# A change to a kernel

A Trainium2 kernel in raw Bass. Each change is traced through the code before it is run; then its result is given, and at the end why.

## The inputs

From the reference program:

~~~python
D_MODEL = 1024
BATCH = 1
SEQ = 256
DEPTH = 2
N_EVEN = (DEPTH + 1) // 2
N_ODD = DEPTH // 2
A_HEADS = 8
A_HEAD_DIM = 64
A_WIDTH = A_HEADS * A_HEAD_DIM
MOBA_BLOCK = 256
MOBA_TOPK = 3
Q_CHUNK = 64
ROPE_THETA = 10000.0
B_HEADS = 8
B_HEAD_K = 32
B_HEAD_V = 64
B_KEY_WIDTH = B_HEADS * B_HEAD_K
B_VAL_WIDTH = B_HEADS * B_HEAD_V
GLA_GATE_RANK = 16
GLA_GATE_NORM = 16.0
GLA_CHUNK = 64
MIX_WIDTH = A_WIDTH + B_VAL_WIDTH
EVEN_PROJ = 3 * A_WIDTH + 2 * B_KEY_WIDTH + B_VAL_WIDTH + GLA_GATE_RANK + B_VAL_WIDTH
EVEN_SPLITS = (
    A_WIDTH,
    2 * A_WIDTH,
    3 * A_WIDTH,
    3 * A_WIDTH + B_KEY_WIDTH,
    3 * A_WIDTH + 2 * B_KEY_WIDTH,
    3 * A_WIDTH + 2 * B_KEY_WIDTH + B_VAL_WIDTH,
    3 * A_WIDTH + 2 * B_KEY_WIDTH + B_VAL_WIDTH + GLA_GATE_RANK,
)
D_RNN = D_MODEL
RG_BLOCKS = 4
RG_BLOCK_W = D_RNN // RG_BLOCKS
RG_CONV = 4
LRU_C = 8.0
D_FF = 3 * D_MODEL
FFN_CONV = 3
NORM_EPS = 1e-6
NEG_INF = -1e30
_first_inputs = first_inputs
CHUNK = 64
def setup_inputs(seed=0):
    out = dict(first_inputs(seed))
    for name, value in second_inputs(seed + 1).items():
        if name != "x":
            out[name + "_2"] = value
    return out
def setup_inputs(seed=0):
    import zlib
    import numpy as np
    out = dict(_drawn_inputs(seed))
    spreads = {}
    factors = {'ffn_norm_g': 4.688,
     'od_b_a': 200.0,
     'od_b_x': 200.0,
     'ffn1_pre_2': 3.134,
     'ffn1_post_2': 4.589,
     'b_gate_2': 35.186,
     'b_pool_group_2': 8.0,
     'pool_scale_2': 10.591,
     'ffn2_pre_2': 3.468,
     'ffn2_post_2': 5.11,
     'od_conv_b': 49.92,
     'od_w_a': 39.024,
     'od_w_x': 24.424,
     'od_lambda': 35.2,
     'mix_post_2': 2.769,
     'od_w_in': 8.0,
     'od_conv_w': 8.0,
     'od_w_out': 8.0}
    for name, (base, spread) in spreads.items():
        noise = np.random.default_rng([zlib.crc32(name.encode()), seed]).standard_normal(out[name].shape)
        drawn = base * np.exp(spread * noise) if base else spread * noise
        out[name] = __import__('jax').numpy.asarray(drawn.astype(out[name].dtype))
    for name, factor in factors.items():
        out[name] = (out[name] * factor).astype(out[name].dtype)
    return out
~~~

## The kernel

This version passes the check below. Parts that the changes do not touch are left out, as marked.

~~~python
from contextlib import ExitStack
import numpy as np
import concourse.bass as bass
from concourse import mybir
from concourse.alu_op_type import AluOpType as ALU
F32 = mybir.dt.float32
F32R = mybir.dt.float32r
U32 = mybir.dt.uint32
ACT = mybir.ActivationFunctionType
AX_X = mybir.AxisListType.X
P = 128
T = 256
D = 1024
KT = D // P
EPS = 1e-6
HEADS = 8
FF1 = 3072 // P
FF2 = 2816 // P
BLOCKS = 16
RING = 4
# ... lines 21 to 26 stand in the diff
        "upB": range(6, FF2),
        "pool_in": range(1, 2),
        "mixed": range(16),
        "up0": range(5, FF1),
        "up1": range(5, FF1)}
MIXED = [("cv", 0), ("cv", 1)]
for _n in range(6):
    MIXED += [("gates", _n), ("cv", _n + 2)]
# ... lines 35 to 41 left out
LAYER = [events("upA", FF2), ("downA", 12, 7), ("bg", 4, 4), events("pool_in", 4), events("mixed", 16), ("conv_out", 4, 4), ("pool", 1, 4), ("pool_out", 4, 4),
         ("w_o", 4, 4), events("upB", FF2), ("downB", 12, 7)]
# ... lines 44 to 55 left out
SPLIT, AXBANKS = 5, (4, 5, 6, 7)
OUT_STAGES = ["ev_out", "down0", "od_out", "down1", "downA", "w_o", "downB"]
POST_STAGES = OUT_STAGES[4:]
HALF_STAGES = ["down0", "down1", "downA", "downB"]
CHUNKS = FIRST_CHUNKS + LAYERS2 * LAYER_CHUNKS
# ... lines 61 to 84 left out
PRE, ACC, GEL, HID, HB = 0, 8, 16, 20, 24
YA, PIN, GA, GP, PRE2, ACC2, UU, INV = 0, 8, 16, 24, 32, 38, 41, 44
WIN, DIFF = 16, 20
XC, GB, RR, II, TMP = 0, 8, 16, 24, 32
class Signal:
    def __init__(self, sem, per_layer=0, base=0):
        self.sem, self.per_layer, self.base = sem, per_layer, base
    def count(self, n, layer=0):
        return self.sem, self.base + n + layer * self.per_layer
    def one(self):
        return self.sem, 1
class Steps:
    def __init__(self, sem, names):
        self.sem, self.names, self.at = sem, names, 0
        assert len(set(names)) == len(names)
    def after(self, name, layer=0):
# ... lines 101 to 106 left out
class Relay:
    def __init__(self, sem, names):
        self.sem, self.names = sem, names
    def after(self, name, layer=0):
        return self.sem, self.names.index(name) + 1 + layer * len(self.names)
    def one(self):
        return self.sem, 1
class Chunk:
    def __init__(self, phase, n, layer=0):
        self.n, self.buf, self.phase, self.layer = n, n % 3, phase, layer
# ... lines 117 to 123 left out
        self.last = self.event + 1 if self.wide else self.event
def chunks(phase, count, layer=0, done=0):
# ... lines 126 to 133 left out
def program(nc, x_in, stream, par1_in, par2_in, ev_const, mask_const, mats, inv_in, out):
    with ExitStack() as ctx:
        def sb(name, shape, dt=F32):
            return ctx.enter_context(nc.sbuf_tensor(name, shape, dt))
        def sem(name):
            return ctx.enter_context(nc.semaphore(name))
# ... lines 140 to 142 left out
        x = sb("x_resid", [P, KT, T])
        xs = sb("x_split", [P, KT, 2, T], F32R)
# ... lines 145 to 154 left out
        par2all = sb("params2", [P, LAYERS2, NPAR2])
        small = sb("small", [P, 88])
        ps = ctx.enter_context(nc.psum_tensor("psum", [P, 8, 512], F32))
        IDENT, ONES, HEADONES = mat[:, 0, :], mat[:, 1, :], mat[:, 2, :]
        eps = small[:, 0:1]
        RINV = ps[:, 6, 0:T]
# ... lines 161 to 165 left out
        def S(a, n=1):
            return scr[:, a:a + n, :]
        def S1(a):
            return scr[:, a, :]
# ... lines 170 to 174 left out
        chunk_done = sem("chunk_multiplied")
        pair_taken = sem("psum_pair_taken")
        up_scaled = sem("up_pair_scaled")
        up_right = sem("up_right_halves_copied")
        const_landed = sem("const_landed")
        x_landed = sem("x_landed")
        par_landed = sem("params1_landed")
# ... lines 182 to 187 stand in the diff
                act.activation(w_hi[:, n % RING, :], raw[:, n % RAWS, :], ACT.Copy).then_inc(hi_ready, 1)
        def refill_hi(act, c):
            round_chunk(act, c.number + RING)
        def rest_chunk(dve, n):
            if n < CHUNKS:
                dve.wait_ge(hi_ready, n + 1)
                dve.tensor_tensor(w_lo[:, n % RING, :], raw[:, n % RAWS, :], w_hi[:, n % RING, :].bitcast(F32),
# ... lines 195 to 197 left out
        def tile(bank_, m):
            return ps[:, bank_, m * T:(m + 1) * T]
        def multiply(pe, c, tiles_, src, k0, nk, first, last, ready=None, blk0=0, signal=None, hooks={}):
            for k in range(nk):
                if ready is not None:
                    pe.wait_ge(*ready(k0 + k))
                for m, dst in enumerate(tiles_):
                    b = (blk0 + k * 2 + m) * P
                    opens = first and k == 0 and (m == 0 or dst is not tiles_[0] and first == "apart")
                    pe.matmul(dst, w_hi[:, c.slot, b:b + P], src[:, k0 + k, 0, :], start=opens, stop=False)
                    pe.matmul(dst, w_hi[:, c.slot, b:b + P], src[:, k0 + k, 1, :], start=False, stop=False)
                    done = pe.matmul(dst, w_lo[:, c.slot, b:b + P], src[:, k0 + k, 0, :], start=False,
                                     stop=last and k == nk - 1 and m == len(tiles_) - 1)
                if k in hooks:
                    hooks[k]()
            if signal is not None:
                done.then_inc(*signal)
        def multiply_wide(pe, c, banks, src, k0, nk, first, last, ready=None, hooks={}):
            for k in range(nk):
                if ready is not None:
                    pe.wait_ge(*ready(k0 + k))
                for m, bank_ in enumerate(banks):
# ... lines 220 to 223 left out
                for m, bank_ in enumerate(banks):
# ... lines 225 to 232 left out
        def alternating(pe, first, second, src, nk, hi, lo, k0=0):
            both = (first, second)
            for c in both:
                pe.wait_ge(pair_taken, c.event + 1)
                pe.wait_ge(lo_ready, c.number + 1)
            for k in range(nk):
                pe.wait_ge(*hi(k0 + k))
# ... lines 240 to 256 left out
        def take_scaled(dve, c, dst, tiles=2):
            dve.wait_ge(chunk_done, c.number + 1)
            if c.wide:
                dve.wait_ge(up_right, WIDE_COUNT[c.number])
                dve.tensor_tensor(dst, ps[:, c.bank:c.bank + 2, 0:T], right_halves(c),
                                  ALU.add).then_inc(pair_taken, 2)
                dve.wait_ge(*taken(c.last))
# ... lines 264 to 266 left out
            dve.tensor_tensor(dst, bank(c.bank, tiles), rinv[:, :].unsqueeze(1).to_broadcast([P, tiles, T]),
                              ALU.mult).then_inc(pair_taken, 1)
        def right_halves(c):
            return S({"pool_in": GP, "mixed": PIN}.get(c.phase, ACC) + 2 * (c.n % RING), 2)
        def copy_right(act, c):
            if c.wide:
                act.activation(right_halves(c), ps[:, c.bank:c.bank + 2, T:2 * T], ACT.Copy).then_inc(up_right, 1)
        def taken(event):
            return pair_taken, event + BANKS + 1
        def pre_tracks(name, layered=False):
            n = KT if layered else 0
            return dict(stat=Relay(sem(name + "_stat"), PRE_STEPS),
                        total=sqacc[:, 1 if layered else 0, :], eps=eps_squared if layered else eps,
                        hi=Signal(sem(name + "_hi_ready"), n), lo=Signal(sem(name + "_lo_ready"), n))
# ... lines 281 to 305 left out
        def residual_pool(pool, tr, l, gain=None):
            pool.wait_ge(*tr["unrms"].count(1, l))
            if gain is not None:
# ... lines 309 to 311 left out
                pool.wait_ge(*tr["scaled"].count(KT))
            for g in range(KT // 2):
                pool.tensor_tensor(x[:, 2 * g:2 * g + 2, :], x[:, 2 * g:2 * g + 2, :],
                                   UNRMS.unsqueeze(1).to_broadcast([P, 2, T]), ALU.mult).then_inc(*tr["resid"].one())
        def fold_dve(dve, both, at, signal):
            dve.wait_ge(*at)
            dve.tensor_tensor(both[:, 0, :], both[:, 0, :], both[:, 1, :], ALU.add).then_inc(*signal)
# ... lines 319 to 324 left out
        def rinv_pe(pe, tr, l):
            pe.wait_ge(*tr["stat"].after("inverse", l))
            for h in range(2):
                ins = pe.matmul(RINV[:, h * P:(h + 1) * P], small[:, 4 + h:5 + h].to_broadcast([P, P]), IDENT,
                                start=h == 0, stop=h == 1)
            ins.then_inc(*tr["stat"].one())
        def split_hi(act, tr, gain, k):
            act.activation(xs[:, bass.ds(k, 1), 0, :], x[:, bass.ds(k, 1), :], ACT.Copy,
                           scale=gain[:, bass.ds(k, 1)]).then_inc(*tr["hi"].one())
        def split_lo(dve, tr, gain, k, l):
            dve.wait_ge(*tr["hi"].count(k + 1, l))
            dve.scalar_tensor_tensor(out=xs[:, bass.ds(k, 1), 1, :], in0=x[:, bass.ds(k, 1), :],
                                     scalar=gain[:, bass.ds(k, 1)],
                                     in1=xs[:, bass.ds(k, 1), 0, :].bitcast(F32),
                                     op0=ALU.mult, op1=ALU.subtract).then_inc(*tr["lo"].one())
        def pre_pe(pe, phases, tr, summed, l, mean=lambda: None, mean_at=0):
            for ph, n in phases:
                done = 0
                if ph == phases[0][0]:
                    alternating(pe, Chunk(ph, 0, l), Chunk(ph, 1, l), xs, KT,
                                lambda k: tr["hi"].count(k + 1, l), lambda k: tr["lo"].count(k + 1, l))
                    c = Chunk(ph, 2, l)
                    pe.wait_ge(pair_taken, c.last + 1)
# ... lines 348 to 351 left out
        def whole_pe(pe, ph, n, l, done=0):
            for c in chunks(ph, n, l, done):
                pe.wait_ge(pair_taken, c.last + 1)
                pe.wait_ge(lo_ready, c.number + 1)
                whole(pe, c)
        def whole(pe, c, hooks={}):
            if c.wide:
                multiply_wide(pe, c, (c.bank, c.bank + 1), xs, 0, KT, True, True, hooks=hooks)
            else:
                multiply(pe, c, pair_tiles(c.bank), xs, 0, KT, True, True, signal=(chunk_done, 1), hooks=hooks)
# ... lines 362 to 396 stand in the diff
                dve.wait_ge(*tr["sq"].count(g + 1, l))
                if g > 1:
                    dve.wait_ge(*tr["acc"].count(g - 1, l))
                first = S(HB, 2) if g == 1 else sqacc[:, :, :]
                dve.tensor_tensor(sqacc[:, :, :], first, S(HB + 2 * g, 2), ALU.add)\
                   .then_inc(*tr["acc"].one())
            fold_dve(dve, sqacc, tr["acc"].count(3, l), tr["acc"].one())
            dve.wait_ge(*tr["acc"].count(4, l))
            dve.scalar_tensor_tensor(out=nxt["total"], in0=MEAN, scalar=D * EPS / P, in1=sqacc[:, 0, :],
                                     op0=ALU.mult, op1=ALU.add).then_inc(*tr["acc"].one())
        def final_act(act, tr, gain):
            for k in range(KT):
                ins = act.activation(S1(HB + k), x[:, k, :], ACT.Square, scale=gain[:, k:k + 1])
                if k % 2:
                    ins.then_inc(*tr["sq"].one())
        def final_dve(dve, tr, nxt):
            for g in range(1, KT // 2):
                dve.wait_ge(*tr["sq"].count(g + 1))
                if g > 1:
                    dve.wait_ge(*tr["acc"].count(g - 1))
                dve.tensor_tensor(S(HB, 2), S(HB, 2), S(HB + 2 * g, 2), ALU.add).then_inc(*tr["acc"].one())
            fold_dve(dve, S(HB, 2), tr["acc"].count(3), tr["acc"].one())
            dve.wait_ge(*tr["acc"].count(4))
            dve.scalar_tensor_tensor(out=nxt["total"], in0=sqacc[:, 0, :], scalar=EPS, in1=S1(HB),
# ... lines 421 to 439 stand in the diff
            tr = {k: Signal(sem(f"{name}_{k}"), n * counts[k]) for k in ("sq", "acc")}
            tr["half"] = Signal(halves_taken, 12 * n, 6 * HALF_STAGES.index(name) if name in HALF_STAGES else 0)
            for k, s_ in last_tiles.items():
                if post or k.startswith("tile6"):
                    at = OUT_STAGES.index(name) if k.startswith("tile6") else POST_STAGES.index(name)
                    tr[k] = Signal(s_, 3 * n, at)
            return tr
        def groups(phase, per, layer):
            for g in range(4):
                cs = [Chunk(phase, g * per + q, layer) for q in range(per)]
                e = E0[phase] + g * (2 if per > 1 else 1) + layer * LAYER_EVENTS
                yield g, cs, e % BANKS, e
        def out_pe(pe, phase, per, src, nk, hi, lo, l, k0=0, tr=None, post=None, done=2):
            if per == 1 and done == 2:
                alternating(pe, Chunk(phase, 0, l), Chunk(phase, 1, l), src, nk, hi, lo, k0)
            for g, cs, pair, event in groups(phase, per, l):
                if per == 1 and g < done:
                    continue
                if per > 1 and g < 3:
                    pe.wait_ge(pair_taken, event + 2)
                    for q, c in enumerate(cs):
                        pe.wait_ge(lo_ready, c.number + 1)
                        multiply_wide(pe, c, (pair, (pair + 1) % BANKS), src, 8 * q, min(8, nk - 8 * q),
                                      q == 0, q == per - 1, lo)
                    continue
                pe.wait_ge(pair_taken, event + 1)
                apart = tr is not None and g == 3
                both = [tile(pair, 0), tile(SPLIT, 0)] if apart else pair_tiles(pair)
                for q, c in enumerate(cs):
                    pe.wait_ge(lo_ready, c.number + 1)
                    n, last, first = min(8, nk - 8 * q), q == per - 1, ("apart" if apart else True) if q == 0 else False
                    if apart and last:
                        tile_by_tile(pe, c, both, src, k0 + 8 * q, n, first, lo, tr, post, l, 4 if done == 3 else 0)
                    else:
                        multiply(pe, c, both, src, k0 + 8 * q, n, first, last, lo, signal=(chunk_done, 1))
        def tile_by_tile(pe, c, both, src, k0, nk, first, ready, tr, post, l, have=0):
            for m, dst in enumerate(both):
                for k in range(have, nk):
                    pe.wait_ge(*ready(k0 + k))
                    b = (k * 2 + m) * P
                    pe.matmul(dst, w_hi[:, c.slot, b:b + P], src[:, k0 + k, 0, :],
                              start=bool(first) and k == 0, stop=False)
                    pe.matmul(dst, w_hi[:, c.slot, b:b + P], src[:, k0 + k, 1, :], start=False, stop=False)
                    done = pe.matmul(dst, w_lo[:, c.slot, b:b + P], src[:, k0 + k, 0, :], start=False,
                                     stop=k == nk - 1)
                done.then_inc(*(tr["tile6_done"].one() if m == 0 else (chunk_done, 1)))
            if post is not None:
                pe.wait_ge(*tr["acc"].count(4, l))
                if post is PN["last"]:
                    sums_pe(pe, (sqacc[:, 0, :],), True, False)
                    pe.wait_ge(*tr["sq7"].count(1, l))
                    sums_pe(pe, (sqb[:, 1, :],), False, True).then_inc(*post["stat"].one())
                    rinv_pe(pe, post, 0)
                    return
                mean_of(pe, sqacc[:, 0, :], True, False)
                pe.wait_ge(*tr["sq7"].count(1, l))
                mean_of(pe, sqb[:, 1, :], False, True).then_inc(*post["stat"].one())
                awake_pe(pe, src, AWAKE)
        def awake_pe(pe, src, n, k0=0):
            for k in range(k0, k0 + n):
                pe.matmul(ps[:, 7, :], src[:, k, 0, 0:P], src[:, k, :, :].rearrange("p a t -> p (a t)"),
                          start=True, stop=True)
        def squares_of(g, nxt):
# ... lines 503 to 509 stand in the diff
                for c in cs if g < 3 else cs[:-1]:
                    act.wait_ge(chunk_done, c.number + 1)
                    refill_hi(act, c)
                c = cs[-1]
                if g < 3:
                    act.wait_ge(*taken(event + (1 if per > 1 else 0)))
                    if nxt is not None:
                        for t in range(2):
                            split_hi(act, nxt, gain, g * 2 + t)
# ... lines 519 to 524 stand in the diff
                    split_hi(act, nxt, gain, 6)
                    act.wait_ge(*taken(event))
                    split_hi(act, nxt, gain, 7)
                    act.activation(sqb[:, :, :], x[:, 6:8, :], ACT.Square).then_inc(*tr["sq"].one())
                    refill_hi(act, c)
# ... lines 530 to 541 stand in the diff
                k = 2 * g + m
                if dst is None:
                    xg = x[:, k:k + n, :]
                    return dve.tensor_tensor(xg, src, xg, ALU.add)
                return dve.tensor_copy(S(dst + k, n), src)
            def sum_squares(g):
                if g > 1:
                    dve.wait_ge(*tr["acc"].count(g - 1, l))
                dve.wait_ge(*tr["sq"].count(g + 1, l))
                dve.tensor_tensor(sqacc[:, :, :], sqacc[:, :, :], squares_of(g, nxt), ALU.add)\
                   .then_inc(*tr["acc"].one())
            for g, cs, pair, event in groups(phase, per, l):
# ... lines 554 to 556 left out
                if g < 3 and per > 1:
                    dve.wait_ge(chunk_done, c.number + 1)
                    for m, bank_ in enumerate((pair, (pair + 1) % BANKS)):
                        evict(g, 1, m, bank(bank_, 1)).then_inc(*tr["half"].one())
                    for m, bank_ in enumerate((pair, (pair + 1) % BANKS)):
                        k = 2 * g + m
                        dve.wait_ge(*tr["half"].count(2 * g + m + 1, l))
                        to = x[:, k:k + 1, :] if dst is None else S(dst + k)
                        dve.tensor_tensor(to, tile(bank_, 1).unsqueeze(1), to, ALU.add).then_inc(pair_taken, 1)
                    refill_lo(dve, c)
                    if nxt is not None:
                        for t in range(2):
                            split_lo(dve, nxt, gain, g * 2 + t, l)
                    if g == 1 or g == 2 and nxt is not None:
                        sum_squares(g)
                    continue
                if g < 3:
                    dve.wait_ge(chunk_done, c.number + 1)
                    evict(g, 2, 0, bank(pair)).then_inc(pair_taken, 1)
                    if phase == "ev_out":
# ... lines 577 to 579 left out
                    if nxt is not None:
                        for t in range(2):
                            split_lo(dve, nxt, gain, g * 2 + t, l)
                    if g == 1 or g == 2 and nxt is not None:
                        sum_squares(g)
                    continue
                dve.wait_ge(*tr["tile6_done"].count(1, l))
                evict(3, 1, 0, bank(pair, 1)).then_inc(*tr["tile6_taken"].one())
                if nxt is None:
                    sum_squares(2)
                    fold_dve(dve, sqacc, tr["acc"].count(2, l), tr["acc"].one())
                    dve.wait_ge(*tr["sq6"].count(1, l))
                    dve.wait_ge(*tr["acc"].count(3, l))
                    dve.tensor_tensor(sqacc[:, 0, :], sqacc[:, 0, :], sqb[:, 0, :], ALU.add)\
# ... lines 594 to 602 stand in the diff
                    sum_squares(3)
                    fold_dve(dve, sqacc, tr["acc"].count(3, l), tr["acc"].one())
                    if phase != "ev_out":
                        refill_lo(dve, c)
            return c
        def summed(tr, l=0):
            return tr["acc"].count(4, l)
        def up_tracks(name, n, layered, conv):
            m = n if layered else 0
            names = ["act", "hidden", "hi", "lo"] + (["taps", "g1", "u1", "gate", "up"] if conv else [])
            return {k: Signal(sem(f"{name}_{k}_ready"), 2 * m if k == "taps" else m) for k in names}
        def scaled(c):
            if c.wide:
                return up_scaled, WIDE_COUNT[c.number]
            return taken(c.event)
        def up_act(act, phase, n, tr, func, conv, pre, l, final=None):
            def gate(c, prev):
                s = (c.n - prev) % RING
                act.wait_ge(*(tr["gate"].count(c.n + 1 - prev, l) if conv else scaled(Chunk(phase, c.n - prev, l))))
                act.activation(S1(GEL + s), S1((ACC + 2 * s + 1) if conv else (PRE + 2 * s)), func)\
                   .then_inc(*tr["act"].one())
            def hi(c, prev):
                s = (c.n - prev) % RING
                act.wait_ge(*tr["hidden"].count(c.n + 1 - prev, l))
                act.activation(hs[:, bass.ds(c.n - prev, 1), 0, :], S(HID + s), ACT.Copy)\
                   .then_inc(*tr["hi"].one())
            def hi_pair(n):
                act.wait_ge(*tr["hidden"].count(n + 2, l))
                act.activation(hs[:, n:n + 2, 0, :], S(HID + n % RING, 2), ACT.Copy).then_inc(tr["hi"].sem, 2)
            def taps(c):
                w, b = conv
                act.wait_ge(*scaled(c))
                for t in range(2):
                    col = c.n * 2 + t
                    act.activation(S1(ACC + 2 * (c.n % RING) + t), S1(PRE + 2 * (c.n % RING) + t), ACT.Identity,
                                   scale=w[:, bass.ds(col * 3 + 2, 1)], bias=b[:, bass.ds(col, 1)])\
                       .then_inc(*tr["taps"].one())
            for c in chunks(phase, n, l):
# ... lines 641 to 673 left out
        def up_dve(dve, phase, n, tr, conv, pre, l, post=None):
# ... lines 675 to 679 left out
            def lo(c, prev):
                s = (c.n - prev) % RING
                dve.wait_ge(*tr["hi"].count(c.n + 1 - prev, l))
# ... lines 683 to 685 left out
            def hidden_pair(n):
# ... lines 687 to 690 left out
                dve.tensor_tensor(S(HID + s, 2), up, S(GEL + s, 2), ALU.mult).then_inc(tr["hidden"].sem, 2)
            def lo_pair(n):
                dve.wait_ge(*tr["hi"].count(n + 2, l))
# ... lines 694 to 751 left out
        N = {n: pre_tracks(n, n in ("normA", "normM", "normB")) for n in
             ("mixnorm0", "ffnnorm0", "mixnorm1", "ffnnorm1", "normA", "normM", "normB")}
        PN = {n: post_tracks(n, n != "final") for n in ("final", "postA", "postM", "postB")}
        PN["last"] = dict(stat=Relay(sem("last_stat"), STAT_STEPS), y=Signal(sem("last_y_ready")),
                          x=Signal(sem("last_x_ready")))
        def post_b(l):
            return PN["postB"] if l + 1 < LAYERS2 else PN["last"]
        def resid_before(name, l):
            if name == "postA":
                return PN["postB"]["resid"].count(4, l - 1) if l else PN["final"]["resid"].count(4)
            return PN["postA" if name == "postM" else "postM"]["resid"].count(4, l)
        halves_taken = sem("halves_taken")
        last_tiles = {k: sem(f"last_{k}") for k in ("tile6_done", "tile6_taken", "sq6", "sq7")}
        O = {n: out_tracks(n, n in ("downA", "w_o", "downB"), n in POST_STAGES) for n in
# ... lines 766 to 768 left out
        start_act = Steps(sem("start_act"), [f"sq{g}" for g in G4])
# ... lines 770 to 820 left out
        pool_first = Signal(sem("pool_first_means"), 4)
        pool_diff = Signal(sem("pool_diff"), 4)
        cv = {k: Signal(sem(f"cv_{k}"), 8) for k in ("u", "tap2", "tap1", "tap0", "z", "hi", "lo")}
        gate_sig = Signal(sem("gate_sigmoid"), 16)
        pool_step = Signal(sem("pool_step_done"), 3)
        PL = {k: Signal(sem(f"pool_{k}"), 4) for k in ("hi", "lo")}
        PO = {k: Signal(sem(f"pool_out_{k}"), 4) for k in ("m", "hi", "lo")}
# ... lines 828 to 838 left out
        def rotated_pe(pe, j):
            pe.wait_ge(*taken(E0["ev_in"] + EV_Q + j))
# ... lines 841 to 856 left out
        def gates_pe(pe):
            pe.wait_ge(*taken(E0["ev_in"] + EV_GK))
# ... lines 859 to 885 left out
        def beside_pe(pe, n):
# ... lines 887 to 893 left out
            if n == 10:
                pe.wait_ge(*ev_dve.after("smask1"))
                pe.wait_ge(*taken(E0["ev_in"] + 8))
# ... lines 897 to 908 left out
        def attention_pe(pe):
# ... lines 910 to 916 left out
            pe.wait_ge(*taken(E0["ev_in"] + 12))
# ... lines 918 to 951 left out
            pe.wait_ge(pair_taken, c.event + 1)
# ... lines 953 to 956 left out
        def attended_pe(pe, g, k0, nk):
            c = Chunk("ev_out", g)
            pe.wait_ge(pair_taken, c.event + 1)
# ... lines 960 to 990 left out
        def beside_act(act, n):
            if n == 3:
# ... lines 993 to 995 left out
                act.activation(sqb[:, :, :], sqb[:, :, :], ACT.Exp, scale=-1.0).then_inc(*ev_act.did("ex"))
# ... lines 997 to 1031 left out
        def attention_act(act):
# ... lines 1033 to 1035 left out
            act.activation(small[:, 56:64], small[:, 48:56], ACT.Exp, scale=-1.0).then_inc(*ev_act.did("lam_ex"))
            act.activation(S(BOG, 4), S(BOG, 4), ACT.Silu).then_inc(*ev_act.did("silu"))
            for t, half_ in enumerate("ab"):
                act.wait_ge(*ev_pe.after(f"lv8{half_}"))
                act.wait_ge(*ev_act.after(f"sel7{half_}"))
                act.activation(decay[:, 4 * t:4 * t + 4, P:2 * P], ps[:, 4 + t, :].rearrange("p (h t) -> p h t", h=4),
                               ACT.Copy).then_inc(*ev_act.did(f"sel8{half_}"))
            pt = S(PT, 12).rearrange("p a t -> p (a t)").rearrange("p (h c) -> p h c", h=HEADS)
            act.wait_ge(*ev_pe.after("pTa"))
            act.activation(pt[:, 0:4, :], ps[:, 0:4, 0:3 * P], ACT.Copy).then_inc(*ev_act.did("pt"))
# ... lines 1046 to 1048 left out
            act.activation(vt, ps[:, 0:2, :], ACT.Copy).then_inc(*ev_act.did("vt"))
# ... lines 1050 to 1056 left out
            act.activation(hs[:, 0:4, 0, :], ps[:, 0:4, 0:T], ACT.Copy).then_inc(*ev_act.did("ohi"))
            act.wait_ge(*ev_dve.after("gm"))
            act.activation(hs[:, 4:8, 0, :], S(OB, 4), ACT.Copy).then_inc(*ev_act.did("ghi"))
        def odd_act(act):
# ... lines 1061 to 1064 left out
            def last_tap(g):
                act.wait_ge(*taken(xr[g].event))
                for t, nm in enumerate("ab"):
                    k = 2 * g + t
                    act.activation(S1(XC + k), S1(TMP + 2 * xr[g].slot + t), ACT.Identity,
                                   scale=par1[:, PAR1["odw"] + 4 * k + 3:PAR1["odw"] + 4 * k + 4],
                                   bias=par1[:, PAR1["odb"] + k:PAR1["odb"] + k + 1]).then_inc(*A.did(f"{nm}_{g}"))
            def xr_high(g):
                act.wait_ge(*od_dve.after(f"b3_{g}"))
                act.activation(hs[:, 8 + 2 * g:10 + 2 * g, 0, :], S(XC + 2 * g, 2), ACT.Copy)\
                   .then_inc(*A.did(f"hi{g}"))
# ... lines 1076 to 1084 left out
            def gelu(c, g):
                act.wait_ge(*taken(c.event))
# ... lines 1087 to 1147 left out
        def hybrid_act(act, l):
# ... lines 1149 to 1165 left out
            def hi(n):
                act.wait_ge(*cv["z"].count(n + 1, l))
                act.activation(hs[:, n:n + 1, 0, :], S(ACC2 + n % 3), ACT.Copy).then_inc(*cv["hi"].one())
            def tap2(n):
                act.wait_ge(*cv["u"].count(n + 1, l))
                act.activation(S1(ACC2 + n % 3), S1(UU + n % 3), ACT.Copy,
                               scale=par2all[:, l, n * 3 + PAR2["cw"] + 2:n * 3 + PAR2["cw"] + 3])\
# ... lines 1173 to 1199 left out
            for g in G4:
# ... lines 1201 to 1204 left out
                act.wait_ge(*taken(E0["pool"] + g + l * LAYER_EVENTS))
                act.activation(hs[:, 16 + 2 * g:18 + 2 * g, 0, :], S(PRE2 + 2 * pair, 2), ACT.Copy)\
                   .then_inc(*PL["hi"].one())
            for g in G4:
# ... lines 1209 to 1212 left out
                act.activation(hs[:, 2 * g:2 * g + 2, 0, :], S(YA + 2 * g, 2), ACT.Copy)\
                   .then_inc(*PO["hi"].one())
        def rope_dve(dve, j):
# ... lines 1216 to 1219 left out
            dve.tensor_tensor(rot, ps[:, 6 + j % 2, :].rearrange("p (b t) -> p b t", b=2),
                              S(SIN).to_broadcast([P, 2, T]), ALU.mult).then_inc(*ev_dve.did(f"rsin{j}"))
# ... lines 1222 to 1224 left out
            dve.tensor_tensor(qk, qk, rot, ALU.add).then_inc(*ev_dve.did(f"rope{j}"))
# ... lines 1226 to 1239 left out
        def normalise_dve(dve, j):
# ... lines 1241 to 1245 left out
            for i, (a, b) in enumerate(((0, P), (P, 3 * P))):
                two = prob[:, 2 * j:2 * j + 2, a:b]
                dve.tensor_tensor(two, two, small[:, 32 + 8 * i + 2 * j:34 + 8 * i + 2 * j].unsqueeze(2)
                                  .to_broadcast([P, 2, b - a]), ALU.mult).then_inc(*ev_dve.did(f"pn{j}_{i}"))
# ... lines 1250 to 1252 left out
        def select_half(dve, i, half_, b0):
# ... lines 1254 to 1259 left out
            if i:
                n = 2 ** (i - 1)
                mask = lv[:, i, :].rearrange("p (m s n) -> p m s n", s=2, n=n)[:, :, 1, :]
                for b in range(2):
                    dst = decay[:, b0:b0 + 4, 2 * b * P:(2 * b + 1) * P]\
# ... lines 1265 to 1268 left out
            else:
                dst = decay[:, b0:b0 + 4, :].rearrange("p h (b t) -> p h b t", t=P)[:, :, 0:3:2, :]
# ... lines 1271 to 1292 left out
        def level_dve(dve, i):
# ... lines 1294 to 1301 left out
            dve.tensor_tensor(F[:, :, 1, :], F[:, :, 1, :], F[:, :, 0, n - 1:n].to_broadcast([P, T // n, n]),
                              ALU.add).then_inc(*V.did(f"f{i}"))
# ... lines 1304 to 1311 left out
        def beside_dve(dve, n):
            V = ev_dve
            if n == 1:
# ... lines 1315 to 1317 left out
                dve.wait_ge(*taken(E0["ev_in"]))
# ... lines 1319 to 1329 left out
            if n == 4:
# ... lines 1331 to 1334 left out
                dve.scalar_tensor_tensor(out=S(GK, 2), in0=sqb[:, :, :], scalar=-1.0 / 16, in1=S(GK, 2),
                                         op0=ALU.mult, op1=ALU.add).then_inc(*V.did("g"))
# ... lines 1337 to 1345 left out
        def attention_dve(dve):
# ... lines 1347 to 1356 left out
            dve.tensor_copy(H(MBUF, 4).rearrange("p a t -> p (a t)").rearrange("p (c n) -> p c n", n=64),
                            small[:, 32:48].unsqueeze(2).to_broadcast([P, 16, 64])).then_inc(*V.did("gexp"))
# ... lines 1359 to 1390 left out
        def odd_dve(dve):
# ... lines 1392 to 1397 left out
            def conv(g):
                dve.wait_ge(*od_act.after(f"b_{g}"))
                for d in (1, 2, 3):
                    for t, nm in enumerate("ab"):
# ... lines 1402 to 1405 left out
                        dve.scalar_tensor_tensor(out=scr[:, XC + k, d:T], in0=scr[:, TMP + 2 * xr[g].slot + t, 0:T - d],
                                                 scalar=par1[:, w:w + 1], in1=scr[:, XC + k, d:T],
                                                 op0=ALU.mult, op1=ALU.add).then_inc(*V.did(f"{nm}{d}_{g}"))
            def xr_low(g):
                dve.wait_ge(*od_act.after(f"hi{g}"))
# ... lines 1411 to 1446 left out
            for h in G4:
                dve.wait_ge(*od_act.after(f"a2{h}"))
                dve.scalar_tensor_tensor(out=S(RR + 2 * h, 2), in0=S(XC + 2 * h, 2), scalar=1.0,
                                         in1=S(RR + 2 * h, 2), op0=ALU.add, op1=ALU.mult).then_inc(*V.did(f"v{h}"))
# ... lines 1451 to 1487 left out
        def hybrid_dve(dve, l):
# ... lines 1489 to 1493 left out
            for g in G4:
# ... lines 1495 to 1499 left out
                if g == 1:
                    inverse_spread(dve, N["normM"], l)
                    dve.wait_ge(*N["normM"]["stat"].after("inverse", l))
# ... lines 1503 to 1507 left out
            for g in G4:
# ... lines 1509 to 1513 left out
                for s in range(g + 1):
                    d = 2 ** s
                    dst = S(WIN + 2 * (s % 2), 2)
                    dve.tensor_copy(dst[:, :, 0:d], src[:, :, 0:d]).then_inc(*pool_dve.did(f"w{g}_{s}"))
# ... lines 1518 to 1547 left out
            def lo(n):
                dve.wait_ge(*cv["hi"].count(n + 1, l))
# ... lines 1550 to 1563 left out
            for g in G4:
# ... lines 1565 to 1568 left out
                dve.tensor_tensor(S(YA + 2 * g, 2), bank(c.bank), S(GA + 2 * g, 2), ALU.mult)\
                   .then_inc(pair_taken, 1)
                refill_lo(dve, c)
            c = Chunk("pool", 0, l)
            for g in G4:
# ... lines 1574 to 1583 left out
                ins.then_inc(pair_taken, 1)
                if g == 3:
                    refill_lo(dve, c)
                dve.wait_ge(*PL["hi"].count(g + 1, l))
# ... lines 1588 to 1590 left out
            for g in G4:
# ... lines 1592 to 1594 left out
                dve.tensor_tensor(pre, bank(c.bank), S(GP + 2 * g, 2), ALU.mult).then_inc(pair_taken, 1)
                dve.wait_ge(*taken(c.event))
                dve.tensor_tensor(S(YA + 2 * g, 2), S(YA + 2 * g, 2), pre, ALU.add).then_inc(*PO["m"].one())
                refill_lo(dve, c)
                dve.wait_ge(*PO["hi"].count(g + 1, l))
# ... lines 1600 to 1604 left out
        def gains2(name, l):
            return par2all[:, l, PAR2[name]:PAR2[name] + KT]
# ... lines 1607 to 1650 left out
        def _(pe):
            pe.sem_inc(pair_taken, BANKS)
            for n in range(13):
                c = Chunk("ev_in", n)
                pe.wait_ge(pair_taken, c.event + 1)
# ... lines 1656 to 1689 left out
            for l in range(LAYERS2):
# ... lines 1691 to 1701 left out
                for g in G4:
                    event = E0["pool"] + g + l * LAYER_EVENTS
                    pe.wait_ge(pair_taken, event + 1)
# ... lines 1705 to 1714 left out
        def _(act):
# ... lines 1716 to 1718 left out
            for k in range(KT):
                split_hi(act, N["mixnorm0"], gains("mix0"), k)
            for g in G4:
                if g > 1:
                    act.wait_ge(*start_dve.after(f"acc{g - 1}"))
                act.activation((sqb if g else sqacc)[:, :, :], x[:, 2 * g:2 * g + 2, :], ACT.Square)\
                   .then_inc(*start_act.did(f"sq{g}"))
# ... lines 1726 to 1738 left out
            out_act(act, "ev_out", 1, O["ev_out"], None, 0, N["ffnnorm0"], gains("ffn0"))
# ... lines 1740 to 1742 left out
            out_act(act, "down0", 3, O["down0"], None, 0, N["mixnorm1"], gains("mix1"))
            odd_act(act)
            out_act(act, "od_out", 1, O["od_out"], None, 0, N["ffnnorm1"], gains("ffn1"))
            cw, cb = PAR1["cw1"], PAR1["cb1"]
            up_act(act, "up1", FF1, U["up1"], ACT.Gelu_apprx_tanh,
                   (par1[:, cw:cw + 144], par1[:, cb:cb + 48]), N["ffnnorm1"], 0)
            act.wait_ge(halved, 2 * LAYERS2 + 1)
            out_act(act, "down1", 3, O["down1"], None, 0, N["normA"], final_pre)
            final_act(act, PN["final"], gains("final"))
# ... lines 1752 to 1764 stand in the diff
                    rms_act(act, PN["last"], 0)
        @block.vector
        def _(dve):
            dve.memset(small[:, 1:2], 1.0)
            dve.memset(small[:, 2:3], EPS * EPS)
            dve.memset(small[:, 0:1], EPS).then_inc(*start_dve.did("eps"))
            rest_chunk(dve, 0)
            dve.wait_ge(x_landed, 16)
            dve.wait_ge(par_landed, 16)
            for k in range(KT):
                split_lo(dve, N["mixnorm0"], gains("mix0"), k, 0)
            for g in range(1, 4):
                dve.wait_ge(*start_act.after(f"sq{g}"))
                if g > 1:
                    dve.wait_ge(*start_dve.after(f"acc{g - 1}"))
                dve.tensor_tensor(sqacc[:, :, :], sqacc[:, :, :], sqb[:, :, :], ALU.add)\
# ... lines 1781 to 1786 left out
            for l in range(LAYERS2):
                for nm in ("postA", "postB"):
                    dve.tensor_scalar(gains2(nm, l), gains2(nm, l), 0.5, None, ALU.mult).then_inc(halved, 1)
            dve.tensor_tensor(final_pre, gains("final"), gains2("preA", 0), ALU.mult).then_inc(halved, 1)
# ... lines 1791 to 1802 left out
            out_dve(dve, "ev_out", 1, O["ev_out"], None, 0, N["ffnnorm0"], gains("ffn0"))
            cw, cb = PAR1["cw0"], PAR1["cb0"]
            up_dve(dve, "up0", FF1, U["up0"], (par1[:, cw:cw + 144], par1[:, cb:cb + 48]), N["ffnnorm0"], 0)
            out_dve(dve, "down0", 3, O["down0"], None, 0, N["mixnorm1"], gains("mix1"))
            odd_dve(dve)
            out_dve(dve, "od_out", 1, O["od_out"], None, 0, N["ffnnorm1"], gains("ffn1"))
            cw, cb = PAR1["cw1"], PAR1["cb1"]
            up_dve(dve, "up1", FF1, U["up1"], (par1[:, cw:cw + 144], par1[:, cb:cb + 48]), N["ffnnorm1"], 0)
            dve.wait_ge(halved, 2 * LAYERS2 + 1)
            out_dve(dve, "down1", 3, O["down1"], None, 0, N["normA"], final_pre)
            final_dve(dve, PN["final"], N["normA"])
            for l in range(LAYERS2):
# ... lines 1815 to 1833 stand in the diff
def pack_stream(i):
    s = np.zeros((STREAM, P, BLOCKS * P), np.float32)
    at = [0]
    def put(a):
        s[at[0], :, :a.shape[1]] = a
        at[0] += 1
    def pairs(w, cols, groups=(range(KT),)):
        for c in cols:
            for ks in groups:
                put(blocks_of(w, ks, c))
# ... lines 1844 to 1870 left out
    for l in range(LAYERS2):
# ... lines 1872 to 1956 left out
~~~

## The check

Each version is built for the chip and then run in the instruction-level simulator with its race detector on. The run must end, and the outputs must be finite and agree with the reference within bounds. A version can fail by a data race, a semaphore race, a deadlock, NaN or inf, wrong values, a read of memory that it has not written, or a refusal by the build. The simulator fills memory that was never written with NaN and refuses most reads of bytes that still belong to an earlier tile. The race detector takes semaphore waits and drains, with what follows from them, as order. Queue order serves between TensorE's matmuls and transposes, except in the row-tile case below; on another engine it does not order a compute instruction's write after an earlier compute instruction's read, whatever the distance. It also counts as data races, when nothing orders them, two engines on one PSUM bank and 32-partition quadrant, reads included; two matmuls from different row tiles of one tiling mode into one bank and quadrant; and two Pool instructions in which different Q7 cores both read or both write the same 16 partitions, the cores being counted from each operand's start partition. A wait on an engine's compute instruction covers its earlier compute instructions. Most reads of SBUF or PSUM bytes last written under another tensor's name are refused, padding included.

## Change 1, to the kernel above

~~~diff
--- before.py
+++ after.py
@@ -21,6 +21,9 @@
 RAWS = 3
 LAYERS2 = 2
 LEVELS = 8
+AHEAD = 3
+LATER = (2, 3, 4, 5, 6, 7, 0, 1)
+CLOSINGS = ("postA", "postM", "postB")
 AWAKE = 6
 MEAN_AT = 4
 WIDE = {"upA": range(5, FF2),
@@ -182,6 +185,7 @@
         out_landed = sem("out_landed")
         inv_landed = sem("inv_landed")
         halved = sem("post_gains_halved")
+        products_ready = sem("closing_products_ready")
         def round_chunk(act, n):
             if n < CHUNKS:
                 act.wait_ge(landed[n % RAWS], n // RAWS * 16 + 16)
@@ -362,35 +366,60 @@
         def post_tracks(name, layered=True):
             n = 1 if layered else 0
             return dict(stat=Relay(sem(name + "_stat"), ["mean", "rms"]),
-                        y=Signal(sem(name + "_y_ready"), 5 * n), x=Signal(sem(name + "_x_ready"), 8 * n),
+                        y=Signal(sem(name + "_y_ready"), 5 * n), x=Signal(sem(name + "_x_ready"), 4 * n),
                         sq=Signal(sem(name + "_squared"), 4 * n), acc=Signal(sem(name + "_summed"), 5 * n),
                         unrms=Signal(sem(name + "_unrms"), n), resid=Signal(sem(name + "_resid"), 4 * n),
                         scaled=Signal(sem(name + "_scaled")))
         def last_x(k):
-            return PN["last"]["x"].count(k + 1 if k < 2 else k // 2 + 2)
+            return PN["last"]["x"].count(k // 2 + 1)
         def squares_act(act, tr, l):
             for g in range(KT // 2):
                 act.activation(S(HB + 2 * g, 2), x[:, 2 * g:2 * g + 2, :], ACT.Square)\
                    .then_inc(*tr["sq"].one())
+        def products_count(name, l):
+            return products_ready, (KT + AHEAD) * (len(CLOSINGS) * l + CLOSINGS.index(name) + 1)
+        def product_act(act, k, source, gain):
+            return act.activation(S1(HB + k), source, ACT.Copy, scale=gain[:, k:k + 1]).then_inc(products_ready, 1)
+        def ahead_act(act, name, l, ngain):
+            act.wait_ge(products_ready, products_count(name, l)[1] - AHEAD - KT + 4)
+            for k in range(AHEAD):
+                act.activation(S1(GEL + k), S1(HB + k), ACT.Copy, scale=ngain[:, k:k + 1]).then_inc(products_ready, 1)
         def post_act(act, tr, nxt, gain, l, last):
             root_act(act, tr, l)
-            for k in range(KT):
-                act.wait_ge(*tr["x"].count(k + 1, l))
-                split_hi(act, nxt, gain, k)
+            for k in LATER:
+                act.wait_ge(*tr["x"].count(LATER.index(k) // 2 + 1, l))
+                if k >= AHEAD:
+                    split_hi(act, nxt, gain, k)
             squares_act(act, tr, l)
             refill_hi(act, last)
-        def post_dve(dve, tr, gain, nxt, ngain, l, next_layer, last, resid):
+        def post_dve(dve, name, tr, nxt, ngain, l, next_layer, last, resid):
             dve.wait_ge(*resid)
             dve.wait_ge(*tr["stat"].after("rms", l))
-            for at, ks in enumerate(((0,), (1,), (2, 3), (4, 5), (6, 7))):
-                k, n = ks[0], len(ks)
+            def rooted(at, k, n):
                 dve.tensor_tensor(x[:, k:k + n, :], x[:, k:k + n, :], RMS.unsqueeze(1).to_broadcast([P, n, T]),
                                   ALU.mult).then_inc(*tr["y"].one())
-                dve.wait_ge(*tr["y"].count(at + 1, l))
-                for j in ks:
-                    dve.scalar_tensor_tensor(out=x[:, j, :], in0=S1(HB + j), scalar=gain[:, j:j + 1],
-                                             in1=x[:, j, :], op0=ALU.mult, op1=ALU.add).then_inc(*tr["x"].one())
+                dve.wait_ge(*tr["y"].count(at, l))
+            def ahead(k):
+                dve.scalar_tensor_tensor(out=xs[:, k, 0, :], in0=x[:, k, :], scalar=ngain[:, k:k + 1],
+                                         in1=S1(GEL + k), op0=ALU.mult, op1=ALU.add).then_inc(*nxt["hi"].one())
+            def added(k):
+                dve.tensor_tensor(x[:, k:k + 2, :], x[:, k:k + 2, :], S(HB + k, 2), ALU.add)\
+                   .then_inc(*tr["x"].one())
+            dve.wait_ge(*products_count(name, l))
+            rooted(1, 0, 1)
+            ahead(0)
+            rooted(2, 1, 1)
+            ahead(1)
+            rooted(3, 2, 2)
+            ahead(2)
+            added(2)
+            rooted(4, 4, 2)
+            added(4)
+            rooted(5, 6, 2)
+            added(6)
+            added(0)
             for k in range(KT):
+                dve.wait_ge(*tr["x"].count(LATER.index(k) // 2 + 1, l))
                 split_lo(dve, nxt, ngain, k, next_layer)
             refill_lo(dve, last)
             for g in range(1, KT // 2):
@@ -421,19 +450,24 @@
                                      op0=ALU.mult, op1=ALU.add).then_inc(*tr["acc"].one())
         def final_mean(pe):
             mean_of(pe, sqacc[:, 0, :], True, True).then_inc(*PN["final"]["stat"].one())
-        def last_dve(dve, gain, resid):
+        def last_dve(dve, resid):
             tr = PN["last"]
             inverse_dve(dve, tr, 0)
             dve.wait_ge(*resid)
             dve.wait_ge(*tr["stat"].after("rinv"))
-            for ks in ((0,), (1,), (2, 3), (4, 5), (6, 7)):
-                k, n = ks[0], len(ks)
-                for j in ks:
-                    dve.scalar_tensor_tensor(out=S1(HB + j), in0=S1(HB + j), scalar=gain[:, j:j + 1],
-                                             in1=RINV, op0=ALU.mult, op1=ALU.mult).then_inc(*tr["y"].one())
-                dve.wait_ge(*tr["y"].count(k + n))
-                dve.tensor_tensor(x[:, k:k + n, :], x[:, k:k + n, :], S(HB + k, n), ALU.add)\
+            dve.wait_ge(products_ready, products_count("postB", LAYERS2 - 1)[1] - AHEAD)
+            def scaled_pair(g):
+                dve.tensor_tensor(S(HB + 2 * g, 2), S(HB + 2 * g, 2), RINV.unsqueeze(1).to_broadcast([P, 2, T]),
+                                  ALU.mult).then_inc(*tr["y"].one())
+            def added_pair(g):
+                dve.wait_ge(*tr["y"].count(g + 1))
+                dve.tensor_tensor(x[:, 2 * g:2 * g + 2, :], x[:, 2 * g:2 * g + 2, :], S(HB + 2 * g, 2), ALU.add)\
                    .then_inc(*tr["x"].one())
+            scaled_pair(0)
+            for g in range(1, KT // 2):
+                scaled_pair(g)
+                added_pair(g - 1)
+            added_pair(KT // 2 - 1)
         def out_tracks(name, layered, post):
             n = 1 if layered else 0
             counts = {"sq": 3 if post else 4, "acc": 4}
@@ -503,7 +537,7 @@
             if g == 0:
                 return sqacc[:, :, :]
             return S(ACC2, 2) if g == 2 and nxt is None else sqb[:, :, :]
-        def out_act(act, phase, per, tr, dst, l, nxt=None, gain=None):
+        def out_act(act, phase, per, tr, dst, l, nxt=None, gain=None, post=None, ngain=None):
             if nxt is None:
                 act.activation(small[:, 6:7], eps, ACT.Sqrt)
             for g, cs, pair, event in groups(phase, per, l):
@@ -519,6 +553,12 @@
                     act.activation(squares_of(g, nxt),
                                    x[:, 2 * g:2 * g + 2, :] if dst is None else S(dst + 2 * g, 2),
                                    ACT.Square).then_inc(*tr["sq"].one())
+                    if post is not None:
+                        act.wait_ge(*tr["sq"].count(g + 1, l))
+                        for k in (2 * g, 2 * g + 1):
+                            product_act(act, k, S1(HB + k), gain)
+                        if g == 1 and ngain is not None:
+                            ahead_act(act, post, l, ngain)
                     continue
                 act.wait_ge(*tr["tile6_taken"].count(1, l))
                 if nxt is not None:
@@ -530,12 +570,16 @@
                     continue
                 act.activation(sqb[:, 0, :], x[:, 6, :] if dst is None else S1(dst + 6), ACT.Square)\
                    .then_inc(*tr["sq6"].one())
+                if post is not None:
+                    act.wait_ge(*tr["sq6"].count(1, l))
+                    product_act(act, 6, S1(HB + 6), gain)
                 if dst is None:
                     act.wait_ge(*taken(event))
                     act.activation(sqb[:, 1, :], x[:, 7, :], ACT.Square).then_inc(*tr["sq7"].one())
                 else:
                     act.wait_ge(chunk_done, c.number + 1)
                     act.activation(sqb[:, 1, :], tile(SPLIT, 0), ACT.Square).then_inc(*tr["sq7"].one())
+                    product_act(act, 7, tile(SPLIT, 0), gain).then_inc(pair_taken, 1)
             return c
         def out_dve(dve, phase, per, tr, dst, l, nxt=None, gain=None):
             def evict(g, n, m, src):
@@ -594,9 +638,9 @@
                        .then_inc(*tr["acc"].one())
                 if nxt is not None:
                     split_lo(dve, nxt, gain, 6, l)
+                if dst is not None:
+                    continue
                 dve.wait_ge(chunk_done, c.number + 1)
-                if dst is not None:
-                    dve.wait_ge(*tr["sq7"].count(1, l))
                 evict(3, 1, 1, bank(SPLIT, 1)).then_inc(pair_taken, 1)
                 if nxt is not None:
                     split_lo(dve, nxt, gain, 7, l)
@@ -1752,13 +1796,14 @@
             for l in range(LAYERS2):
                 more = l + 1 < LAYERS2
                 up_act(act, "upA", FF2, U["upA"], ACT.Silu, None, N["normA"], l, None if l else PN["final"])
-                last = out_act(act, "downA", 3, O["downA"], HB, l)
+                last = out_act(act, "downA", 3, O["downA"], HB, l, None, gains2("postA", l), "postA", gains2("mpre", l))
                 post_act(act, PN["postA"], N["normM"], gains2("mpre", l), l, last)
                 hybrid_act(act, l)
-                last = out_act(act, "w_o", 1, O["w_o"], HB, l)
+                last = out_act(act, "w_o", 1, O["w_o"], HB, l, None, gains2("mpost", l), "postM", gains2("preB", l))
                 post_act(act, PN["postM"], N["normB"], gains2("preB", l), l, last)
                 up_act(act, "upB", FF2, U["upB"], ACT.Silu, None, N["normB"], l)
-                last = out_act(act, "downB", 3, O["downB"], HB, l)
+                last = out_act(act, "downB", 3, O["downB"], HB, l, None, gains2("postB", l), "postB",
+                               gains2("nextA", l) if more else None)
                 if more:
                     post_act(act, PN["postB"], N["normA"], gains2("nextA", l), l, last)
                 else:
@@ -1815,19 +1860,19 @@
                 more = l + 1 < LAYERS2
                 up_dve(dve, "upA", FF2, U["upA"], None, N["normA"], l, (PN["postB"], l - 1) if l else (PN["final"], 0))
                 last = out_dve(dve, "downA", 3, O["downA"], HB, l)
-                post_dve(dve, PN["postA"], gains2("postA", l), N["normM"], gains2("mpre", l), l, l, last,
+                post_dve(dve, "postA", PN["postA"], N["normM"], gains2("mpre", l), l, l, last,
                          resid_before("postA", l))
                 hybrid_dve(dve, l)
                 last = out_dve(dve, "w_o", 1, O["w_o"], HB, l)
-                post_dve(dve, PN["postM"], gains2("mpost", l), N["normB"], gains2("preB", l), l, l, last,
+                post_dve(dve, "postM", PN["postM"], N["normB"], gains2("preB", l), l, l, last,
                          resid_before("postM", l))
                 up_dve(dve, "upB", FF2, U["upB"], None, N["normB"], l, (PN["postM"], l))
                 last = out_dve(dve, "downB", 3, O["downB"], HB, l)
                 if more:
-                    post_dve(dve, PN["postB"], gains2("postB", l), N["normA"], gains2("nextA", l), l, l + 1, last,
+                    post_dve(dve, "postB", PN["postB"], N["normA"], gains2("nextA", l), l, l + 1, last,
                              resid_before("postB", l))
                 else:
-                    last_dve(dve, gains2("postB", l), resid_before("postB", l))
+                    last_dve(dve, resid_before("postB", l))
 def blocks_of(w, ks, cols):
     a = np.stack([w[k * P:(k + 1) * P, c * P:(c + 1) * P] for k in ks for c in cols])
     return a.transpose(1, 0, 2).reshape(P, -1)
~~~

### Trace

1. The diff, hunk by hunk.
 - Constants: AHEAD = 3, LATER = (2..7, 0, 1), CLOSINGS.
 - A new semaphore `products_ready`.
 - `post_tracks` x becomes 4 per layer; `last_x` indexes pairs.
 - New `products_count`, `product_act` (S1(HB+k) scaled) and `ahead_act` (writes S1(GEL+k), slots 16 to 18). `post_act` walks LATER and splits only k >= 3.
 - `post_dve` is rewritten with `rooted`, `ahead` (writes xs[:, k, 0]) and `added` (writes x pairs).
 - `last_dve` works in pairs on HB 24 to 31.
 - `out_act` scales products in place; product 7 comes from PSUM bank 5 and increments `pair_taken`.
 - `out_dve` drops its tile-7 eviction when dst is set.
 - The callers pass gains and names.

2. Counts of `products_ready`. One closing makes 8 products plus 3 aheads, 11 in all. `products_count("postA", 0)` is 11, and "postM" at layer 0 is 22. `ahead_act` for postA waits 11 - 3 - 8 + 4 = 4, which is met after the products of g = 0 and g = 1 (k = 0..3), issued just before it. For the last postB, ngain is None, so 8 are made; `products_count("postB", 1)` = 66, minus AHEAD is 63, and 55 + 8 = 63. ACT alone increments it. The counts agree.

3. In-place products: is S1(HB+k) read by the square while the product rewrites it? `act.wait_ge(*tr["sq"].count(g + 1, l))` stands before the g-loop products, and `sq6` before product 6. For downA and downB DVE writes HB 2g and 2g+1 in both eviction passes before the second `pair_taken` increment, and ACT waits `taken(event + 1)`; for w_o one eviction writes both, and ACT waits `taken(event)`. HB+7 is now first written by `product_act(act, 7, ...)` and read by DVE after `products_count`. Closed by these waits.

4. PSUM bank 5 for product 7. ACT reads it twice, after `chunk_done` of the final chunk. The DVE eviction is removed, so no second engine reads bank 5 there. ACT may read PSUM, and its output here is SBUF. The `pair_taken` increment moves to ACT: do increments from two engines mix? At g = 2 ACT waited on `taken`, and at g = 3 on `tile6_taken`, so DVE's earlier increments are behind it. DVE's next `pair_taken` increments follow its wait on `products_count`; product 7 is earlier on ACT than at least the last counted increment. For the full count 11, product 7 is itself the last. Ordered.

5. The lost `chunk_done` wait on DVE with dst set. `refill_lo(dve, last)` in `post_dve` overwrites `w_lo` weights that PE reads in the chunk before that one. DVE first waits `tr["stat"].after("rms", l)`. `tile_by_tile` issues the mean after the last tile, and the rms follows it on ACT. The weights are therefore finished with.

6. GEL slots 16 to 18. For downA and downB the last users are the gate outputs, read by `hidden` on DVE before any down group can finish on hs. For w_o they alias GA, read by `S(GA + 2 * g, 2)` before the PO values that w_o multiplies. `ahead_act` runs after the group-1 evictions of the closing, so these reads precede it. `squares_of` uses sqacc, sqb and ACC2, 38 and 39 in the hybrid layout. No clash.

7. `nxt["hi"]` now has two writers: DVE adds 3 through `ahead`, ACT adds 5. ACT's first split is k = 3, after x count `LATER.index(3) // 2 + 1` = 1. That is `added(2)`, issued after `ahead(2)`, and a wait on a compute instruction covers its engine's earlier compute instructions. So hi passes 1, 2, 3 on DVE, then 4 to 8 on ACT. ACT's order is 2 to 7 with k < 3 skipped, then 0 and 1 skipped, so count k + 1 names split k. No semaphore mixing.

8. `post_dve` run by hand, with y and x from zero.
 - `rooted(1, 0, 1)` writes x[:, 0], y = 1, waited. `ahead(0)` reads x[:, 0].
 - `rooted(2, 1, 1)` writes x[:, 1], waits y = 2. That wait covers `ahead(0)`. `ahead(1)` reads x[:, 1].
 - `rooted(3, 2, 2)` writes x[:, 2:4], waits y = 3, covering `ahead(1)`. `ahead(2)` reads `in0=x[:, k, :]` with k = 2.
 - `added(2)` writes `x[:, k:k + 2, :]`, that is x[:, 2:4].
 - `rooted(4, 4, 2)` waits y = 4.

9. Is the write of x[:, 2] in `added(2)` ordered after the read in `ahead(2)`? Between them there is nothing: `ahead` ends with `.then_inc(*nxt["hi"].one())`, nobody on DVE waits on it there, and `added` has no wait of its own. The last wait before is y = 3, which names `rooted(3, 2, 2)`, earlier than `ahead(2)`. The wait on y = 4, which would cover `ahead(2)`, comes after `added(2)` has issued. By the check's rule, queue order on an engine other than TensorE does not order a write after an earlier read. The Trainium skill's VectorE page likewise says its DRAIN is a start-to-start gap and not a data-visibility fence. The write of slice 2 stays unordered with the read.

10. The other pairs. `added(0)` writes x[:, 0:2] after `ahead(0)` and `ahead(1)`; the waits y = 2 and y = 3 cover both. `added(4)` and `added(6)` touch slices that no `ahead` reads, each after its own y wait. `split_lo` waits x count 4 for k = 0 and 1, and hi count k + 1. Only `ahead(2)` beside `added(2)` is open, in each of the closings that call `post_dve`.

11. `last_dve`: `scaled_pair(g)` writes HB pairs and `added_pair(g - 1)` waits y = g, which names `scaled_pair(g - 1)`. Its x writes are ordered after the residual by `resid`. It holds.

12. Liveness: DVE's waits need ACT products that depend on nothing later on DVE, and ACT's x waits are met by unconditional increments. No cycle appears.

13. Weighing: the counts, PSUM handover and buffer aliases close. The adjacent read and write of x[:, 2, :] on DVE in `post_dve` has no semaphore between, on every schedule and already in the first postA. The forecast is a data race reported there; the values themselves would probably come out right.

Verdict before the run: it fails with a data race (chance of passing: 7 in 100).

### Result

The version was refused by the build.

~~~text
AssertionError: I-15056: 2 semaphore updates (closing_products_ready, psum_pair_taken) on one instruction; bass accepts 1. The compiler would reject psum_pair_taken. Put psum_pair_taken on a later instruction.
  line 1998, in kernel: program(nc, *args, out)
  line 1758, in program: @block.scalar
  line 1799, in _: last = out_act(act, "downA", 3, O["downA"], HB, l, None, gains2("postA", l), "postA", gains2("mpre", l))
  line 582, in out_act: product_act(act, 7, tile(SPLIT, 0), gain).then_inc(pair_taken, 1)
~~~

## Trying a fix

The message names `closing_products_ready` and `psum_pair_taken` on one instruction, where 1 update is accepted. `product_act` already ends in `.then_inc(products_ready, 1)`; the change's tile-7 line chains `.then_inc(pair_taken, 1)` to it. The bank must be released only after ACT's square and product have read bank 5. DVE's wait for the closing's products covers both: 11 of them, or 8 in the last one, since product 7 comes last. `dve.sem_inc(pair_taken, 1)` after that wait, in `post_dve` and `last_dve`, releases it once and keeps this release on DVE, as before the change. Separately, steps 8 to 10 found `added(2)` writing x[:, 2] with no wait after `ahead(2)` reads it; moving `rooted(4, 4, 2)` between them supplies one, y = 4.

~~~diff
--- before.py
+++ after.py
@@ -407,4 +407,5 @@
                    .then_inc(*tr["x"].one())
             dve.wait_ge(*products_count(name, l))
+            dve.sem_inc(pair_taken, 1)
             rooted(1, 0, 1)
             ahead(0)
@@ -413,6 +414,6 @@
             rooted(3, 2, 2)
             ahead(2)
+            rooted(4, 4, 2)
             added(2)
-            rooted(4, 4, 2)
             added(4)
             rooted(5, 6, 2)
@@ -457,4 +458,5 @@
             dve.wait_ge(*tr["stat"].after("rinv"))
             dve.wait_ge(products_ready, products_count("postB", LAYERS2 - 1)[1] - AHEAD)
+            dve.sem_inc(pair_taken, 1)
             def scaled_pair(g):
                 dve.tensor_tensor(S(HB + 2 * g, 2), S(HB + 2 * g, 2), RINV.unsqueeze(1).to_broadcast([P, 2, T]),
@@ -580,5 +582,5 @@
                     act.wait_ge(chunk_done, c.number + 1)
                     act.activation(sqb[:, 1, :], tile(SPLIT, 0), ACT.Square).then_inc(*tr["sq7"].one())
-                    product_act(act, 7, tile(SPLIT, 0), gain).then_inc(pair_taken, 1)
+                    product_act(act, 7, tile(SPLIT, 0), gain)
             return c
         def out_dve(dve, phase, per, tr, dst, l, nxt=None, gain=None):
~~~

Product 7 now carries one update, and each closing still adds one `pair_taken` for its last event. The DVE release follows a wait covering both ACT reads of bank 5. The y = 4 wait orders `ahead(2)` before `added(2)`, and the x counts keep their order. Open risks are that the race detector orders a standalone increment differently, or that a left-out line holds another hazard that the build refusal hid. Neither looks likely, so passing is favoured. Chance of passing: 77 in 100.

The patched version passed the check.

The run confirms that the patched version builds and passes; it was not run on a chip. The patch cures the fault. It gives up an earlier release of bank 5, now behind the residual and rms waits (in `last_dve`, `rinv`), and moves `added(2)` behind `rooted(4, 4, 2)`. ACT could instead release the bank after waiting for product 7. No run tested the reorder alone, so its need is not proven.

## Why change 1 failed

The rule that decides is the builder's own, given in its message: one semaphore update per instruction. It is applied while the scalar block is traced, at the first closing, so nothing later was checked in that run. Before the change, DVE's tile-7 eviction carried only the `pair_taken` update, and `product_act` and `products_ready` did not exist.

On a chip. The build refuses this version, so no program exists and nothing reaches a chip.

The trace in hindsight. Step 4 went wrong. It named product 7 both as a `pair_taken` increment and as the last of the 11 on `products_ready`, but asked only whether increments from two engines mix, never whether one instruction may carry both updates. Step 2 had counted that same product among the 8. Reading the body of `product_act` beside its tile-7 caller would have shown the chain.

Step 4's remark that product 7 is earlier than "at least the last counted increment" is also false, as its own next sentence shows: product 7 comes after the aheads, so it is the eleventh increment itself (the eighth in the last postB, which has no aheads).

Step 13 and the verdict forecast failure but named the wrong kind: the build refused the version, so the race detector never ran.

The unordered pair of steps 8 to 10 was not reached by that run. The patched version removes it in the same patch, with `rooted(4, 4, 2)` and its y = 4 wait between `ahead(2)` and `added(2)`. That the failing version would have been reported for it is likely by the check's rule, but no run shows it.

To carry over. When a helper returns an instruction that already carries a `then_inc`, check every caller that chains another: here the builder accepts one semaphore update per instruction, so a second completion needs its own carrier or the wait must use the one update there is.
